# A change to a kernel

A Trainium2 kernel in Tile. Each change is traced through the code before it is run; then its result is given, and at the end why.

## The inputs

From the reference program:

~~~python
D_MODEL = 2048
BATCH = 1
SEQ = 512
DEPTH = 2
GRID_W = 64
CTX_LEN = 256
D_MIX = D_MODEL
D_CONV = D_MIX // 4
D_ATTN = D_MIX // 2
D_POOL = D_MIX // 4
N_HEADS = 8
V_DIM = D_ATTN // N_HEADS
QK_DIM = V_DIM // 2
ATTN_SCALE = QK_DIM ** -0.5
Q_BLOCK = 128
CONV_W = 3
POOL_WINDOWS = (2, 4, 8, 16)
N_POOL_GROUPS = 4
POOL_GROUP = D_POOL // N_POOL_GROUPS
ROPE_THETA = 10000.0
LN_EPS = 1e-5
RMS_EPS = 1e-5
DEEPNORM_ALPHA = (2 * DEPTH) ** 0.25
DEEPNORM_BETA = (8 * DEPTH) ** -0.25
SPLIT_SIZES = (D_CONV, D_CONV, D_CONV, D_CONV, D_ATTN, D_ATTN, D_ATTN, D_ATTN, D_POOL, D_POOL)
SPLIT_POINTS = tuple(int(s) for s in np.cumsum(SPLIT_SIZES)[:-1])
D_IN = sum(SPLIT_SIZES)
ATT_K_OFF = 4 * D_CONV + D_ATTN
ATT_V_END = 4 * D_CONV + 3 * D_ATTN
DEPTH_2 = 1
D_MIX_2 = D_MODEL
HEAD_DIM = 64
D_ATTN_2 = D_MIX_2 // 2
D_CONV_2 = D_MIX_2 - D_ATTN_2
N_Q_HEADS = D_ATTN_2 // HEAD_DIM
N_KV_HEADS = 4
GQA_GROUP = N_Q_HEADS // N_KV_HEADS
D_KV = N_KV_HEADS * HEAD_DIM
def setup_inputs(seed=0):
    out = dict(first_inputs(seed))
    for name, value in second_inputs(seed + 1).items():
        if name != "x":
            out[name + "_2"] = value
    return out
def setup_inputs(seed=0):
    import zlib
    import numpy as np
    out = dict(_drawn_inputs(seed))
    spreads = {}
    factors = {'ctx': 4.619,
     'b_mod': 6.473,
     'lam_q1': 8.0,
     'lam_k1': 8.0,
     'lam_q2': 8.0,
     'lam_k2': 8.0,
     'subln_g': 52.34,
     'pool_scale': 58.128,
     'sinks_2': 21.111,
     'rel_bias_2': 3.016}
    for name, (base, spread) in spreads.items():
        noise = np.random.default_rng([zlib.crc32(name.encode()), seed]).standard_normal(out[name].shape)
        drawn = base * np.exp(spread * noise) if base else spread * noise
        out[name] = __import__('jax').numpy.asarray(drawn.astype(out[name].dtype))
    for name, factor in factors.items():
        out[name] = (out[name] * factor).astype(out[name].dtype)
    return out
~~~

## The kernel

This version passes the check below. Parts that the changes do not touch are left out, as marked.

~~~python
import itertools
import math
from contextlib import ExitStack
import numpy as np
import concourse.bass as bass
import concourse.tile as tile
from concourse import mybir
from concourse._compat import with_exitstack
from concourse.masks import make_identity
F32 = mybir.dt.float32
F32R = mybir.dt.float32r
BF16 = mybir.dt.bfloat16
AF = mybir.ActivationFunctionType
ALU = mybir.AluOpType
AX = mybir.AxisListType
PSUM = bass.MemoryType.PSUM
DRAM = bass.MemoryType.DRAM
KT = 16
NL = 512
NCX = 256
NT = NL + NCX
D = 2048
LN_EPS = 1e-5
ALPHA_1 = 4.0 ** 0.25
ALPHA_2 = 2.0 ** 0.25
KORDER = (4, 5, 6, 7, 8, 9, 10, 11, 0, 1, 12, 13, 2, 14, 15, 3)
SWAP16 = [(j + 16) % 32 for j in range(32)]
PK = {}
_o = 0
for _n, _w in (
    ("b_mod0", 48), ("b_mod1", 48), ("b_ada", 48), ("ln_g0", 16), ("ln_g1", 16), ("ln_b0", 16),
    ("ln_b1", 16), ("conv_w0", 12), ("conv_w1", 12), ("subln0", 1), ("subln1", 1), ("psc0", 4),
    ("psc1", 4), ("cw2", 248), ("cb2", 8), ("clg2", 8), ("clb2", 8), ("bpw2", 8),
# ... lines 34 to 36 left out
PACK_W = _o
PACK_1 = PK["cw2"][0]
@with_exitstack
def mixer_stack_kernel(ctx: ExitStack, tc: tile.TileContext, a: dict, out: bass.AP):
    nc = tc.nc
    const = ctx.enter_context(tc.tile_pool(name="const", bufs=1))
    wp = ctx.enter_context(tc.tile_pool(name="wp", bufs=1))
    cp = ctx.enter_context(tc.tile_pool(name="cp", bufs=1))
    pp = ctx.enter_context(tc.tile_pool(name="pp", bufs=1, space=PSUM))
    dp = ctx.enter_context(tc.tile_pool(name="dp", bufs=1, space=DRAM))
    def pool(name, side):
        return tc.tile_pool(name=name, bufs=1, side=side, reuse_waits="tile")
    def ps_m(w=512):
        return pp.tile([128, w], F32, name="ps_m", tag="m", bufs=4)
    def ps_s():
        return pp.tile([128, 2, 512], F32, name="ps_s", tag="s", bufs=1)
    def ps_t():
        return pp.tile([128, 512], F32, name="ps_t", tag="t", bufs=1)
    def ps_v():
        return pp.tile([128, 512], F32, name="ps_v", tag="v", bufs=1)
    ident = const.tile([128, 128], F32, name="ident")
    make_identity(nc, ident)
    ones_f = wp.tile([128, 128], F32, name="ones_f", tag="wraw", bufs=4)
    nc.vector.memset(ones_f, 1.0 / 1024.0)
    ones_r = const.tile([128, 128], F32R, name="ones_r")
    nc.vector.tensor_copy(ones_r, ones_f)
    eps_t = const.tile([128, 1], F32, name="eps_t")
    nc.vector.memset(eps_t, LN_EPS)
    nhalf = const.tile([128, 1], F32, name="nhalf")
    nc.vector.memset(nhalf, -0.5)
    mone = const.tile([128, 1], F32, name="mone")
    nc.vector.memset(mone, -1.0)
    pk = const.tile([128, PACK_1], F32, name="pk")
    late = {}
    def P(name):
        o, w = PK[name]
        if o >= PACK_1:
            return late["pack"][:, o - PACK_1:o - PACK_1 + w]
        return pk[:, o:o + w]
    sink = const.tile([128, 16], F32, name="sink")
    rope_c = const.tile([128, NL], F32, name="rope_c")
    rope_s = const.tile([128, NL], F32, name="rope_s")
    subg, neglam, psc = [], [], []
    def derive_constants():
        lamv = wp.tile([128, 512], F32, name="lamv", tag="wraw", bufs=4)
        nc.sync.dma_start(lamv, a["lamv"].partition_broadcast(128))
        nc.sync.dma_start(sink, a["sinks"].partition_broadcast(128))
        for l in range(2):
            lam_init = 0.8 - 0.6 * math.exp(-0.3 * l)
            s = const.tile([128, 1], F32, name=f"subg{l}")
            nc.vector.tensor_scalar(s, P(f"subln{l}"), (1.0 - lam_init) * 0.5, None, op0=ALU.mult)
            subg.append(s)
            dots = const.tile([128, 2], F32, name=f"dots{l}")
# ... lines 90 to 95 left out
            ex = const.tile([128, 2], F32, name=f"lex{l}")
            nc.scalar.activation(ex, dots, AF.Exp)
            ng = const.tile([128, 1], F32, name=f"neglam{l}")
# ... lines 99 to 101 left out
            p = const.tile([128, 4], F32, name=f"psc{l}")
# ... lines 103 to 106 left out
    Yd = [dp.tile([128, NT], F32, name=f"yd{k}") for k in range(KT)]
    Zd = [dp.tile([128, D], F32, name=f"zd{t}") for t in range(6)]
    Gd = {n: dp.tile([1, D], F32, name=f"gd_{n}") for n in ("l0", "c0", "l1", "s", "sh_l", "sh_c")}
    EARLY = ((0, 0), (0, 1), (0, 2), (1, 0))
    PUd = {e: dp.tile([128, NT], F32, name=f"pud{e[0]}{e[1]}") for e in EARLY}
    GATES = (52, 53, 54, 55, 12, 13, 14, 15)
    PGd = [dp.tile([128, NT], F32, name=f"pgd{g}") for g in range(8)]
    def sub_lo(lo, src, hi, eng):
        eng.tensor_tensor(lo, src, hi.bitcast(F32), op=ALU.subtract)
    lo_plan = {"cycle": "P", "n": 0}
    def lo_engine():
        c = lo_plan["cycle"]
        lo_plan["n"] += 1
        return nc.gpsimd if c[lo_plan["n"] % len(c)] == "P" else nc.vector
    def load_chunk(*srcs, narrow=None):
        n = 1 if narrow else 2
        hi, lo = (
            narrow.tile([128, 512], F32R, name=f"n{x}", tag=f"n{x}", bufs=2) if narrow else
            wp.tile([128, 1024], F32R, name=f"w{x}", tag=f"w{x}", bufs=3) for x in ("hi", "lo")
        )
        for i in range(n):
            sl = slice(i * 512, (i + 1) * 512)
            raw = wp.tile([128, 512], F32, name="wraw", tag="wraw", bufs=4)
# ... lines 130 to 133 left out
    def mm3(targets, whi, wlo, first, last):
        for p, (w, part) in enumerate(((whi, 0), (whi, 1), (wlo, 0))):
            for ps, mv in targets:
                nc.tensor.matmul(ps, w, mv[part], start=(first and p == 0), stop=(last and p == 2))
    def operands(*parts, c0=0):
        return lambda k: [(ps, tuple(t[k][:, i, c0:c0 + ps.shape[-1]] for i in (0, 1))) for ps, t in parts]
    side = {"steps": iter(()), "n": 0, "late": 800}
    def along(steps, n):
        side["steps"], side["n"] = steps, n
    def advance(n):
        with tc.high_priority(offset=-side["late"]):
            for _ in range(n):
                next(side["steps"], None)
    def finish():
        advance(10 ** 4)
        side["n"] = 0
    class Unit:
        pass
    def unit_steps(w, n, movs):
        ch = None
        for k in range(KT):
            c, i = divmod(k, 8)
            if i == 0:
                ch = load_chunk(w[n, c])
            hi, lo = (t[:, i * 128:(i + 1) * 128] for t in ch)
            mm3(movs(k), hi, lo, k == 0, k == KT - 1)
    def unit(w, n, H, Hc=None):
        u = Unit()
        u.lat, u.cx = ps_m(), None
        parts = [(u.lat, H)]
        if Hc is not None:
            u.cx = ps_m(NCX)
            parts.append((u.cx, Hc))
        unit_steps(w, n, operands(*parts))
        advance(side["n"])
        return u
    def side_units(n, zero=None):
        us = [Unit() for _ in range(n)]
        cs = ps_s()
        if zero is None:
            narrow = (cs[:, 0, :NCX], cs[:, 1, :NCX], ps_t()[:, :NCX], ps_v()[:, :NCX])
        else:
            narrow = [cs[:, i // 2, (i % 2) * NCX:(i % 2 + 1) * NCX] for i in range(4)] + [ps_v()[:, :NCX]]
            for b in range(2):
                nc.tensor.matmul(cs[:, b], zero[:, :128], zero, start=True, stop=False)
        for i, u in enumerate(us):
            u.lat = ps_m() if i < 4 else ps_t()
            u.cx = narrow[i]
            u.shared = zero is not None and i < 4
        us[0].close = cs if zero is not None else None
        return us
    def side_steps(w, ns, us, H, Hc, k, ch, xp=None, zero=None):
# ... lines 186 to 201 left out
        if k == KT - 1 and us[0].close is not None:
            for b in range(2):
                nc.tensor.matmul(us[0].close[:, b], zero[:, :128], zero, start=False, stop=True)
    def silu2(dst, src, tmp):
        nc.scalar.activation(tmp, src, AF.Tanh, scale=0.5)
        nc.vector.scalar_tensor_tensor(dst, tmp, 1.0, src, op0=ALU.add, op1=ALU.mult)
    mods = {}
    def load_cvec(xp, i, tag):
        c = xp.tile([128, D], F32, name=f"ca{i}", tag=tag)
        for h in range(2):
            sl = slice(h * 1024, (h + 1) * 1024)
            nc.sync.dma_start(c[:, sl], a["cc"][i, sl].partition_broadcast(128))
        return c
    def silu_cvec(xp, c):
        t = xp.tile([128, 2, 512], F32, name="cth", tag="gjunk", bufs=1)
        for h in range(4):
            sl = slice(h * 512, (h + 1) * 512)
            nc.scalar.activation(t[:, h % 2], c[:, sl], AF.Tanh, scale=0.5)
            nc.vector.scalar_tensor_tensor(c[:, sl], t[:, h % 2], 1.0, c[:, sl], op0=ALU.add, op1=ALU.mult)
    def cvecs(xp, *idx):
        cs = [load_cvec(xp, i, f"ca{n}") for n, i in enumerate(idx)]
        for c in cs:
            silu_cvec(xp, c)
        return cs
    def new_mod(name):
        mods[name] = const.tile([128, 48], F32, name=f"mod_{name}")
    def load_gemv(xp, src, bufs):
        wm = xp.tile([128, D], F32, name="wm", tag="wm", bufs=bufs)
        nc.sync.dma_start(wm, src)
        return wm
    def dot(xp, wm, ca, dst, scale=0.5, last=False, split=False):
        if last and split:
            nc.gpsimd.tensor_tensor(wm, wm, ca, op=ALU.mult)
            nc.scalar.activation(wm, wm, AF.Copy, scale=scale, accum_out=dst)
        else:
            pr = wm if last else xp.tile([128, D], BF16, name="gjunk", tag="gjunk", bufs=1)
            nc.vector.scalar_tensor_tensor(pr, wm, scale, ca, op0=ALU.mult, op1=ALU.mult, accum_out=dst)
    def gemv(xp, src, vecs, wm_bufs=2, split=False):
        wm = load_gemv(xp, src, wm_bufs)
        for i, (ca, name, bias, n) in enumerate(vecs):
            dst = mods[name][:, n:n + 1]
            dot(xp, wm, ca, dst, last=i == len(vecs) - 1, split=split)
            nc.vector.tensor_tensor(dst, dst, P(bias)[:, n:n + 1], op=ALU.add)
    def mod_row(name, c0, dst):
        tp = ps_t()
        nc.tensor.transpose(tp[:16, :128], mods[name][:, c0:c0 + 16], ident)
        row = const.tile([16, 128], F32, name="grow", tag="gpart", bufs=1)
        nc.vector.tensor_copy(row, tp[:16, :128])
        nc.sync.dma_start(Gd[dst][0].rearrange("(r c) -> r c", r=16), row)
    def fold(name, g, b):
        m = mods[name]
        G = const.tile([128, 16], F32, name=f"G_{name}")
        B = const.tile([128, 16], F32, name=f"B_{name}")
        nc.vector.tensor_scalar(G, m[:, 16:32], 1.0, None, op0=ALU.add)
        nc.vector.tensor_tensor(B, G, b, op=ALU.mult)
        nc.vector.tensor_tensor(B, B, m[:, 0:16], op=ALU.add)
        nc.vector.tensor_tensor(G, G, g, op=ALU.mult)
        return G, B
    def rope(tp, dst, ps):
        sh = tp.tile([128, NL], F32, name="rsh", tag="rsh", bufs=1)
        nc.vector.stream_shuffle(sh, ps, SWAP16)
        nc.vector.tensor_tensor(dst, ps, rope_c, op=ALU.mult)
        nc.gpsimd.tensor_tensor(sh, sh, rope_s, op=ALU.mult)
        nc.gpsimd.tensor_tensor(dst, dst, sh, op=ALU.add)
    def evict_q(ap_, u, T):
        qr = ap_.tile([128, NT], F32, name="qr", tag="qr", bufs=1)
        rope(ap_, qr[:, :NL], u.lat)
        if u.cx is not None:
            nc.scalar.copy(qr[:, NL:], u.cx)
        Q0 = ap_.tile([128, T], F32R, name="Q0", tag="Q0", bufs=2)
        Q1 = ap_.tile([128, T], F32R, name="Q1", tag="Q1", bufs=2)
        nc.scalar.copy(Q0[0:64, :T], qr[0:64, :T])
        nc.scalar.copy(Q1[64:128, :T], qr[64:128, :T])
        sub_lo(Q0[64:128, :T], qr[0:64, :T], Q0[0:64, :T], nc.vector)
        sub_lo(Q1[0:64, :T], qr[64:128, :T], Q1[64:128, :T], nc.vector)
        return Q0, Q1
    def evict_k(ap_, u):
        kr = ap_.tile([128, NT], F32, name="qr", tag="qr", bufs=1)
        rope(ap_, kr[:, NCX:], u.lat)
        nc.scalar.copy(kr[:, :NCX], u.cx)
        KH0 = ap_.tile([128, NT], F32R, name="KH0", tag="KH0", bufs=1)
        KH1 = ap_.tile([128, NT], F32R, name="KH1", tag="KH1", bufs=1)
        KL = ap_.tile([128, NT], F32R, name="KL", tag="KL", bufs=1)
        nc.scalar.copy(KH0[0:64], kr[0:64])
        nc.scalar.copy(KH1[64:128], kr[64:128])
        nc.vector.tensor_copy(KH0[64:128], kr[0:64])
        nc.vector.tensor_copy(KH1[0:64], kr[64:128])
        sub_lo(KL[0:64], kr[0:64], KH0[0:64], nc.vector)
        sub_lo(KL[64:128], kr[64:128], KH1[64:128], nc.vector)
        return KH0, KH1, KL
    def evict_v(ap_, u, vT):
        nc.scalar.copy(vT[:, NCX:], u.lat)
        nc.scalar.copy(vT[:, :NCX], u.cx)
        Vh = ap_.tile([128, 6, 128], F32R, name="Vh", tag="Vh", bufs=1)
        Vl = ap_.tile([128, 6, 128], F32R, name="Vl", tag="Vl", bufs=1)
        for r in range(2):
            tp = ps_t()
            for i in range(3):
                kt = 3 * r + i
                nc.tensor.transpose(tp[:, i * 128:(i + 1) * 128], vT[:, kt * 128:(kt + 1) * 128], ident)
            tv = tp[:, :384].rearrange("p (k d) -> p k d", k=3)
            nc.scalar.copy(Vh[:, 3 * r:3 * r + 3], tv)
            nc.vector.tensor_tensor(
                Vl[:, 3 * r:3 * r + 3], tv, Vh[:, 3 * r:3 * r + 3].bitcast(F32), op=ALU.subtract
            )
        return Vh, Vl
    def attend(ap_, l, h, Q, K, V, SG, T):
        Q0, Q1 = Q
        KH0, KH1, KL = K
        Vh, Vl = V
        for qp in range(T // 256):
            nkt = 6 if qp < 2 else 2
            nk = nkt * 128
            ncol = nk // 2 if nkt == 6 else nk
            nch = nk // ncol
            aTh = ap_.tile([128, 6, 256], F32R, name="aTh", tag="aTh", bufs=1)
            aTl = ap_.tile([128, 6, 256], F32R, name="aTl", tag="aTl", bufs=1)
            for qi in range(2):
                q0 = qp * 256 + qi * 128
                es, ds = [], []
                for m, (Qm, KHm, r0) in enumerate(((Q0, KH0, 0), (Q1, KH1, 64))):
                    ps = ps_s()
                    for c in range(nch):
                        o = ps[:, c, :ncol]
                        nc.tensor.matmul(
                            o, Qm[:, q0:q0 + 128], KHm[:, c * ncol:(c + 1) * ncol], start=True, stop=False
                        )
                        nc.tensor.matmul(
                            o, Qm[r0:r0 + 64, q0:q0 + 128], KL[r0:r0 + 64, c * ncol:(c + 1) * ncol],
                            start=False, stop=True,
                        )
                    sv = ps[:, :nch, :ncol]
                    mx = ap_.tile([128, 1], F32, name="mx", tag="mx", bufs=4)
                    nc.vector.reduce_max(mx, sv, axis=AX.XY)
                    nb = ap_.tile([128, 1], F32, name="nb", tag="nb", bufs=4)
                    nc.vector.tensor_scalar(nb, mx, -0.125, None, op0=ALU.mult)
                    e = ap_.tile([128, NT], F32, name=f"E{m}", tag=f"E{m}", bufs=2 - m)
                    d = ap_.tile([128, 1], F32, name="dn", tag="dn", bufs=4)
                    nc.scalar.activation(
                        e[:, :nk].rearrange("p (c n) -> p c n", c=nch), sv, AF.Exp, bias=nb, scale=0.125,
                        accum_out=d,
                    )
                    r = ap_.tile([128, 1], F32, name="rd", tag="rd", bufs=4)
                    nc.vector.reciprocal(r, d)
                    es.append(e)
                    ds.append(r)
                nc.vector.tensor_tensor(ds[1], ds[1], neglam[l], op=ALU.mult)
                E0, E1 = (e[:, :nk] for e in es)
                nc.vector.tensor_scalar(E1, E1, ds[1], None, op0=ALU.mult)
                nc.vector.scalar_tensor_tensor(E0, E0, ds[0], E1, op0=ALU.mult, op1=ALU.add)
                for r in range((nkt + 2) // 3):
                    n = min(3, nkt - 3 * r)
                    tp = ps_t()
                    for i in range(n):
                        kt = 3 * r + i
                        nc.tensor.transpose(tp[:, i * 128:(i + 1) * 128], E0[:, kt * 128:(kt + 1) * 128], ident)
                    tv = tp[:, :n * 128].rearrange("p (k d) -> p k d", k=n)
                    dh = aTh[:, 3 * r:3 * r + n, qi * 128:(qi + 1) * 128]
                    dl = aTl[:, 3 * r:3 * r + n, qi * 128:(qi + 1) * 128]
                    nc.scalar.copy(dh, tv)
                    nc.vector.tensor_tensor(dl, tv, dh.bitcast(F32), op=ALU.subtract)
            ov = ps_v()
            o = ov[:, :256]
            for kt in range(nkt):
                for p, (v, t) in enumerate(((Vh, aTh), (Vh, aTl), (Vl, aTh))):
                    nc.tensor.matmul(
                        o, v[:, kt], t[:, kt], start=(kt == 0 and p == 0), stop=(kt == nkt - 1 and p == 2)
                    )
            y = SG[:, qp * 256:(qp + 1) * 256]
            nc.vector.scalar_tensor_tensor(y, o, subg[l], y, op0=ALU.mult, op1=ALU.mult)
            o2 = ap_.tile([128, 256], F32, name="o2", tag="o2", bufs=1)
            nc.scalar.square(o2, o)
            o2h = ap_.tile([128, 256], F32R, name="o2h", tag="o2h", bufs=1)
            o2l = ap_.tile([128, 256], F32R, name="o2l", tag="o2l", bufs=1)
            nc.vector.tensor_copy(o2h, o2)
            sub_lo(o2l, o2, o2h, nc.vector)
            msv = ps_v()
            ms = msv[:, :256]
            nc.tensor.matmul(ms, ones_r, o2h, start=True, stop=False)
            nc.tensor.matmul(ms, ones_r, o2l, start=False, stop=True)
            if qp == 0:
                rt = ap_.tile([128, 512], F32, name="rt", tag="rt", bufs=1)
                nc.scalar.copy(rt[:, :256], ms)
                continue
            r = slice(256, 512) if qp == 1 else slice(0, 256)
            nc.scalar.copy(rt[:, r], ms)
            n = 512 if qp == 1 else 256
            nc.scalar.activation(rt[:, :n], rt[:, :n], AF.Sqrt, bias=eps_t, scale=8.0)
            for i in range(n // 256):
                q0 = (0, 256)[i] if qp == 1 else 512
                ri = rt[:, i * 256:(i + 1) * 256]
                y = SG[:, q0:q0 + 256]
                nc.vector.reciprocal(ri, ri)
                nc.vector.tensor_tensor(y, y, ri, op=ALU.mult)
            o = 0 if qp == 1 else 512
            nc.sync.dma_start(Yd[4 + h][:, o:o + n], SG[:, o:o + n])
    def attention(ap_, l, w, H, Hc, started=None):
        cx = Hc if l == 0 else None
        T = NT if l == 0 else NL
        for h in range(8):
            if h == 0 and started:
                uq, uk, uv, ug = started
            else:
                uq = unit(w, 16 + h, H, cx)
            Q = evict_q(ap_, uq, T)
            if not (h == 0 and started):
                uk = unit(w, 24 + h, H, Hc)
            K = evict_k(ap_, uk)
            if not (h == 0 and started):
                uv = unit(w, 32 + h, H, Hc)
            vT = ap_.tile([128, NT], F32, name="vT", tag="qr", bufs=1)
            V = evict_v(ap_, uv, vT)
            if not (h == 0 and started):
                ug = unit(w, 40 + h, H, cx)
            SG = ap_.tile([128, T], F32, name="SG", tag="SG", bufs=1)
            for ps, o, n in ((ug.lat, 0, NL), (ug.cx, NL, NCX)):
                if ps is not None:
                    th = ap_.tile([128, NL], F32, name="rsh", tag="rsh", bufs=1)
                    silu2(SG[:, o:o + n], ps, th[:, :n])
            attend(ap_, l, h, Q, K, V, SG, T)
        for e in EARLY:
            if e[0] == l:
                u = unit(w, 48 + e[1], H, cx)
                t = ap_.tile([128, NT], F32, name="pu", tag="qr", bufs=1)
                nc.scalar.copy(t[:, :NL], u.lat)
                if l == 0:
                    nc.scalar.copy(t[:, NL:], u.cx)
                nc.sync.dma_start(PUd[e][:, :T], t[:, :T])
    def early_gate(xp, g):
        t = xp.tile([128, NT], F32, name="pgr", tag="pgr", bufs=1)
        nc.sync.dma_start(t, PGd[g])
        for v, (o, n) in enumerate(((0, NL), (NL, NCX))):
            nc.vector.tensor_scalar(t[:, o:o + n], t[:, o:o + n], pgb[:, v, g:g + 1], None, op0=ALU.add)
        return t
    def conv_tile(xp, l, w, j, H, cx, T):
        seqs = ((0, 0, NL), (NL, NL + 2, NCX))[:1 if cx is None else 2]
        pt = lambda u, o: u.lat if o == 0 else u.cx
        cw = P(f"conv_w{l}")
        u = unit(w, j, H, cx)
        uu = xp.tile([128, T], F32, name="uu", tag="uu", bufs=1)
        for o, vo, n in seqs:
            nc.scalar.copy(uu[:, o:o + n], pt(u, o))
        V = xp.tile([128, T + 4], F32, name="V", tag="V", bufs=1)
        u = unit(w, 8 + j, H, cx)
        yc = xp.tile([128, T], F32, name="yc", tag="yc", bufs=1)
        for o, vo, n in seqs:
            nc.vector.memset(V[:, vo:vo + 1], 0.0)
            nc.vector.memset(V[:, vo + n + 1:vo + n + 2], 0.0)
            nc.vector.tensor_tensor(V[:, vo + 1:vo + 1 + n], pt(u, o), uu[:, o:o + n], op=ALU.mult)
            y = yc[:, o:o + n]
            nc.vector.tensor_scalar(y, V[:, vo:vo + n], cw[:, j:j + 1], None, op0=ALU.mult)
            for i in (1, 2):
                nc.vector.scalar_tensor_tensor(
                    y, V[:, vo + i:vo + i + n], cw[:, 4 * i + j:4 * i + j + 1], y, op0=ALU.mult, op1=ALU.add
                )
        u = unit(w, 4 + j, H, cx)
        for o, vo, n in seqs:
            nc.vector.tensor_tensor(yc[:, o:o + n], pt(u, o), yc[:, o:o + n], op=ALU.mult)
        gate = early_gate(xp, 4 + j) if l == 0 else unit(w, 12 + j, H, cx)
        for o, vo, n in seqs:
            th = xp.tile([128, NL], F32, name="th", tag="th", bufs=2)
# ... lines 463 to 467 left out
    def pool_tile(xp, l, w, g, H, cx, T):
# ... lines 469 to 471 left out
        W = T + 16 * len(seqs)
        U = xp.tile([128, T + 32], F32, name="U", tag="V", bufs=1)
# ... lines 474 to 481 left out
        rc = xp.tile([128, T], F32, name="rc", tag="dl", bufs=1)
        nc.sync.dma_start(rc, a["rcount"][g, :T].partition_broadcast(128))
        s, step, wd = U, 1, W
        while step < win:
            wd -= step
            s2 = xp.tile([128, T + 32], F32, name="S2", tag="pgr" if step in (1, 4) else "dh", bufs=1)
            nc.gpsimd.tensor_tensor(s2[:, :wd], s[:, :wd], s[:, step:step + wd], op=ALU.add)
            s, step = s2, step * 2
        dd = xp.tile([128, T], F32, name="dd", tag="yc", bufs=1)
# ... lines 491 to 494 left out
        dh = xp.tile([128, T], F32R, name="dh", tag="dh", bufs=1)
        dl = xp.tile([128, T], F32R, name="dl", tag="dl", bufs=1)
        nc.scalar.copy(dh[:, :T], dd[:, :T])
        sub_lo(dl[:, :T], dd[:, :T], dh[:, :T], nc.gpsimd)
        pw = xp.tile([128, 128], F32, name="pw", tag="pw", bufs=1)
        nc.sync.dma_start(pw, a["pool_w"][l, g])
        ph = xp.tile([128, 128], F32R, name="ph", tag="ph", bufs=1)
        pl = xp.tile([128, 128], F32R, name="pl", tag="pl", bufs=1)
# ... lines 503 to 505 left out
        y = xp.tile([128, T], F32, name="yp", tag="yc", bufs=1)
        for o, vo, n in seqs:
            th = xp.tile([128, NL], F32, name="th", tag="th", bufs=2)
# ... lines 509 to 515 left out
    def y_tiles(pool_, name, n, tag, ks=KT):
        ts = [pool_.tile([128, 2, n], F32R, name=f"{name}{k}", tag=f"{tag}{k}") for k in reversed(range(ks))]
        return ts[::-1]
    def load_y(yp, t, o, n, k):
        raw = yp.tile([128, n], F32, name=f"yraw{n}", tag=f"yraw{n}", bufs=2)
        nc.sync.dma_start(raw, Yd[k][:, o:o + n])
        nc.scalar.copy(t[:, 0], raw)
        sub_lo(t[:, 1], raw, t[:, 0], nc.gpsimd if k % 2 else nc.vector)
        return t[:, 0], t[:, 1]
    def w_out_group(rp, w, Y, toks, res, gate, alpha, bufs=4, raw=False):
        n = len(toks)
        rs = [rp.tile([128, D], F32, name="r", tag="r", bufs=bufs) for _ in toks]
        st = [rp.tile([128, 4, 6], F32, name="bst", tag="bst", bufs=6) for _ in toks]
        for cc in range(4):
# ... lines 530 to 534 left out
            gt = rp.tile([128, 512], F32, name="gt", tag="gt", bufs=1)
# ... lines 536 to 554 left out
        for i in range(n):
            mv = rp.tile([128, 2], F32, name="mv", tag="mv", bufs=6)
            nc.vector.bn_aggr(mv, st[i])
            rstd = rp.tile([128, 1], F32, name="rstd", tag="rstd", bufs=6)
            nc.vector.tensor_scalar(rstd, mv[:, 1:2], LN_EPS, None, op0=ALU.add)
            nc.gpsimd.tensor_tensor(rstd, rstd, nhalf, op=ALU.pow)
            if raw:
                nm = rp.tile([128, 1], F32, name="nm", tag="nm", bufs=6)
# ... lines 563 to 568 left out
    def make_h(rp, rs, H, G, B, c0=0):
        n = len(rs)
        for k in range(KT):
# ... lines 572 to 574 left out
            hf = rp.tile([128, 512], F32, name="hf", tag="hf", bufs=2)
# ... lines 576 to 581 left out
    def res_dram(rp, src):
        def f(row, cc):
            t = rp.tile([128, 512], F32, name="xr", tag="xr", bufs=3)
            nc.sync.dma_start(t, src[row * 128:(row + 1) * 128, cc * 512:(cc + 1) * 512])
            return t
        return f
    def res_norm(rp, l):
        cache = {}
        def f(row, cc):
            sl = slice(cc * 512, (cc + 1) * 512)
            if cc not in cache:
                ts = []
                for nm in ("ln_g", "ln_b"):
                    t = rp.tile([128, 512], F32, name=f"x{nm}", tag=f"x{nm}", bufs=1)
# ... lines 596 to 599 left out
            t = rp.tile([128, 512], F32, name="xr", tag="xr", bufs=3)
# ... lines 601 to 605 left out
    L, R = "left", "right"
    es_h = ExitStack()
    hp = es_h.enter_context(pool("h0", L))
    H = [hp.tile([128, 2, NL], F32R, name=f"h0_{k}") for k in range(KT)]
    Hc = [cp.tile([128, 2, NCX], F32R, name=f"hc0_{k}", tag=f"c{k}") for k in range(KT)]
# ... lines 611 to 614 left out
    pgb = const.tile([128, 2, 8], F32, name="pgb")
    w0 = a["w_in"][0]
    halves = (("l0", 0, NL, H), ("c0", NL, NCX, Hc))
    with pool("start", R) as sp:
# ... lines 619 to 623 left out
        def split_h(k, hf, i, eng):
            nm, o, n, dst = halves[i]
            nc.scalar.copy(dst[k][:, 0], hf[:, o:o + n])
            sub_lo(dst[k][:, 1], hf[:, o:o + n], dst[k][:, 0], eng)
        zf = sp.tile([128, 512], F32, name="zf")
        nc.vector.memset(zf, 0.0)
        zero = sp.tile([128, 512], F32R, name="zero")
        nc.vector.tensor_copy(zero, zf)
        for p, (g0, n) in enumerate(((0, 5), (5, 3))):
            z = zero if n > 4 else None
            ns, us, ch = GATES[g0:g0 + n], side_units(n, z), []
            for k in range(KT):
                if p == 0:
                    wm = wms.pop() if wms else load_gemv(sp, a["w_mod"][0][16 + k], 3)
                    xr = sp.tile([128, NT], F32, name="xT", tag="xT", bufs=2)
                    nc.sync.dma_start(xr[:, :NL], a["xT"][k])
                    nc.sync.dma_start(xr[:, NL:], a["ctxT"][k])
                    hf = sp.tile([128, NT], F32, name="hf0", tag="hf0", bufs=2)
                    s1 = [sp.tile([128, 1], F32, name=f"s1{i}", tag=f"s1{i}", bufs=3) for i in range(2)]
                    def scale(i):
                        if k == 0 and i == 1:
                            silu_cvec(sp, cc_)
                        dot(sp, wm, (cl, cc_)[i], s1[i], last=i == 1, split=k % 2 == 1)
                        b = P("b_mod0")[:, 16 + k:17 + k]
                        nc.vector.tensor_scalar(s1[i], s1[i], b, 1.0, op0=ALU.add, op1=ALU.add)
                    def rows(i):
                        nm, o, n, dst = halves[i]
                        nc.scalar.activation(hf[:, o:o + n], xr[:, o:o + n], AF.Copy, scale=s1[i])
                        split_h(k, hf, i, nc.vector)
# ... lines 653 to 658 left out
            for g, u in enumerate(us):
                pg = sp.tile([128, NT], F32, name="pg", tag="xT", bufs=2)
                nc.scalar.copy(pg[:, :NL], u.lat)
                nc.vector.tensor_copy(pg[:, NL:], u.cx)
                nc.sync.dma_start(PGd[g0 + g], pg)
        ns, us, ch = (16, 24, 32, 40), side_units(4), []
        for k in range(KT):
            hf = sp.tile([128, NT], F32, name="hf0", tag="hf0", bufs=2)
            for i, (nm, o, n, dst) in enumerate(halves):
                nc.vector.scalar_tensor_tensor(
                    hf[:, o:o + n], dst[k][:, 0].bitcast(F32), mods[nm][:, k:k + 1], dst[k][:, 1].bitcast(F32),
                    op0=ALU.add, op1=ALU.add,
                )
                split_h(k, hf, i, nc.gpsimd if k % 2 == 0 else nc.vector)
            side_steps(w0, ns, us, H, Hc, k, ch)
        derive_constants()
        mod_row("l0", 0, "sh_l")
        mod_row("c0", 0, "sh_c")
    def dots(xp, vecs, scale, srcs, dst, bufs, pool_every=0):
        n = len(srcs)
        for q in range(4):
            sl = slice(q * 512, (q + 1) * 512)
            vs = []
            for v, src in enumerate(vecs):
                t = xp.tile([128, 512], F32, name=f"gv{v}", tag=f"gv{v}", bufs=1)
                if isinstance(src, str):
                    nc.sync.dma_start(t, Gd[src][0, sl].partition_broadcast(128))
                else:
                    nc.sync.dma_start(t, a["cc"][src, sl].partition_broadcast(128))
                    th = xp.tile([128, 512], F32, name="gw", tag="gw", bufs=bufs)
                    nc.scalar.activation(th, t, AF.Tanh, scale=0.5)
                    nc.vector.scalar_tensor_tensor(t, th, 1.0, t, op0=ALU.add, op1=ALU.mult)
                vs.append(t)
            part = dst
            if q:
                t = const.tile([128, 2, 32], F32, name="gpart", tag="gpart", bufs=1)
                part = [t[:, v] for v in range(len(vs))]
            for i, src in enumerate(srcs):
                w = xp.tile([128, 512], F32, name="gw", tag="gw", bufs=bufs)
                nc.sync.dma_start(w, src[:, sl])
                for v, t in enumerate(vs):
                    if pool_every and (i * len(vs) + v) % pool_every == 0:
                        pr = xp.tile([128, 512], F32, name="gpr", tag="gj", bufs=1)
                        nc.gpsimd.tensor_tensor(pr, w, t, op=ALU.mult)
                        nc.scalar.activation(pr, pr, AF.Copy, scale=scale, accum_out=part[v][:, i:i + 1])
                        continue
                    junk = xp.tile([128, 512], F32, name="gpr", tag="gj", bufs=1)
                    nc.vector.scalar_tensor_tensor(
                        junk, w, scale, t, op0=ALU.mult, op1=ALU.mult, accum_out=part[v][:, i:i + 1]
                    )
                yield
            if q:
                for d, p in zip(dst, part):
                    nc.vector.tensor_tensor(d[:, :n], d[:, :n], p[:, :n], op=ALU.add)
    def mod_dots(xp, names, vecs, w, bias, n0, n1, bufs=2, pool_every=0):
        dst = [mods[nm][:, n0:n1] for nm in names]
        yield from dots(xp, vecs, 0.5, [w[i] for i in range(n0, n1)], dst, bufs, pool_every)
        for d in dst:
            nc.vector.tensor_tensor(d, d, P(bias)[:, n0:n1], op=ALU.add)
    def mod_dots1(xp, l, n0, n1, bufs=2, pool_every=0):
        return mod_dots(xp, (f"l{l}", f"c{l}"), (0, 1), a["w_mod"][l], f"b_mod{l}", n0, n1, bufs, pool_every)
    def mod_dots2(xp, n0, n1, bufs=2, pool_every=0):
        return mod_dots(xp, ("s",), (2,), a["w_ada"][0], "b_ada", n0, n1, bufs, pool_every)
    with pool("attn0", R) as ap_:
        along(itertools.chain(
            dots(ap_, ("sh_l", "sh_c"), 1.0, [a["w_gateT"][g] for g in range(8)], [pgb[:, 0], pgb[:, 1]], 2, 1),
            mod_dots1(ap_, 0, 32, 48, 2, 1),
        ), 3)
        attention(ap_, 0, w0, H, Hc, started=us)
        finish()
    steps = [(kind, int(j)) for kind, j in (x.split() for x in
             ("conv 0", "pool 0", "conv 1", "pool 1", "conv 2", "pool 2", "pool 3", "conv 3"))]
    es_y = ExitStack()
    raw_pool = []
    def branch(xp, l, H, cx, T, steps):
        for kind, j in steps:
            (conv_tile if kind == "conv" else pool_tile)(xp, l, a["w_in"][l], j, H, cx, T)
    def early_y(l, n):
        yp = es_y.enter_context(pool(f"y{l}a", (R, L)[l]))
        raw_pool.append(yp)
        return [load_y(yp, yp.tile([128, 2, NL], F32R, name=f"y{l}_{k}"), 0, NL, k) for k in KORDER[:n]]
    def late_y(l, Y):
        yp = es_y.enter_context(pool(f"y{l}b", (R, L)[l]))
        ks = KORDER[len(Y):]
        ts = [yp.tile([128, 2, NL], F32R, name=f"y{l}_{k}") for k in reversed(ks)]
        return Y + [load_y(raw_pool[-1], t, 0, NL, k) for k, t in zip(ks, reversed(ts))]
    xp = es_h.enter_context(pool("conv0", L))
    branch(xp, 0, H, Hc, NT, steps[:1])
    mod_row("l0", 32, "l0")
    mod_row("c0", 32, "c0")
    Y = early_y(0, 6)
    with pool("dots1", R) as gp:
        along(mod_dots1(gp, 1, 0, 20, 4), 10)
        branch(xp, 0, H, Hc, NT, steps[1:])
        finish()
    es_h.close()
    Y = late_y(0, Y)
    lo_plan["cycle"] = "PD"
    es_r = ExitStack()
    rp = es_r.enter_context(pool("r0", L))
    new_mod("s")
    along(mod_dots1(rp, 1, 20, 32, 4), 2)
    rs = w_out_group(rp, a["w_out"][0], Y, [(t, t) for t in range(4)], res_dram(rp, a["x"]), "l0", ALPHA_1)
    finish()
    F_l1 = fold("l1", P("ln_g0"), P("ln_b0"))
    F_c1 = fold("c1", P("ln_g0"), P("ln_b0"))
    es_y.close()
    es_h = ExitStack()
    hp = es_h.enter_context(pool("h1", R))
    H = [hp.tile([128, 2, NL], F32R, name=f"h1_{k}") for k in range(KT)]
    make_h(rp, rs, H, *F_l1)
    for t in range(4):
        nc.sync.dma_start(Zd[t], rs[t])
    Yc = [load_y(rp, t, NL, NCX, k) for k, t in zip(KORDER, y_tiles(cp, "yc0_", NCX, "c"))]
    along(mod_dots2(rp, 0, 8, 4), 1)
    rs = w_out_group(rp, a["w_out"][0], Yc, [(0, 0), (1, 1)], res_dram(rp, a["ctx"]), "c0", ALPHA_1)
    finish()
    Hc = [cp.tile([128, 2, NCX], F32R, name=f"hc1_{k}", tag=f"c{k}") for k in range(KT)]
    make_h(rp, rs, Hc, *F_c1)
    es_r.close()
    lo_plan["cycle"] = "P"
    with pool("attn1", L) as ap_:
        along(mod_dots2(ap_, 8, 40, 2, 1), 4)
        attention(ap_, 1, a["w_in"][1], H, Hc)
        finish()
    xp = es_h.enter_context(pool("conv1", R))
    branch(xp, 1, H, None, NL, steps[:1])
    with pool("gemv1", L) as gp:
        cl, cs = cvecs(gp, 0, 2)
        todo = [(a["w_mod"][1][n], [(cl, "l1", "b_mod1", n)]) for n in range(32, 48)]
        todo += [(a["w_ada"][0][n], [(cs, "s", "b_ada", n)]) for n in range(40, 48)]
        for i in range(4):
            for src, vecs in todo[6 * i:6 * i + 6]:
                gemv(gp, src, vecs)
            branch(xp, 1, H, None, NL, steps[i + 1:i + 2])
        mod_row("l1", 32, "l1")
        mod_row("s", 32, "s")
        F_s = fold("s", P("ln_g1"), P("ln_b1"))
    es_y = ExitStack()
    Y = early_y(1, 10)
    branch(xp, 1, H, None, NL, steps[5:])
    es_h.close()
    Y = late_y(1, Y)
    lo_plan["cycle"] = "PD"
    es_r = ExitStack()
    rp = es_r.enter_context(pool("r1", R))
    Ha = [cp.tile([128, 2, 256], F32R, name=f"h2a_{k}", tag=f"c{k}") for k in range(KT)]
    rs = w_out_group(rp, a["w_out"][1], Y, [(0, 0), (1, 1)], res_norm(rp, 0), "l1", ALPHA_1)
    make_h(rp, rs, Ha, *F_s)
    for t in range(2):
        nc.sync.dma_start(Zd[t], rs[t])
    rs = w_out_group(rp, a["w_out"][1], Y, [(2, 2), (3, 3)], res_norm(rp, 0), "l1", ALPHA_1)
    es_y.close()
    es_h = ExitStack()
    hp = es_h.enter_context(pool("h2", L))
    H = [hp.tile([128, 2, NL], F32R, name=f"h2_{k}") for k in range(KT)]
    make_h(rp, rs, H, *F_s, c0=256)
    for t in range(2):
        nc.sync.dma_start(Zd[2 + t], rs[t])
    w2 = a["w_in_2"]
    first = (28, 20, 29, 21)
    begun = {n: ps_m() for n in first}
    for n in first:
        unit_steps(w2, n, operands((begun[n][:, :256], Ha)))
    for n in first:
        unit_steps(w2, n, operands((begun[n][:, 256:], H), c0=256))
    for k in range(KT):
        nc.scalar.copy(H[k][:, :, :256], Ha[k].bitcast(F32))
    es_r.close()
    def proj(n):
        return begun[n] if n in begun else unit(w2, n, H).lat
    lo_plan["cycle"] = "P"
    acc = [cp.tile([128, NL], F32, name=f"acc{j}", tag=f"c{j}") for j in range(8)]
    es_s = ExitStack()
    sgp = es_s.enter_context(pool("sgc", R))
    late["pack"] = sgp.tile([128, PACK_W - PACK_1], F32, name="pack2")
    nc.sync.dma_start(late["pack"], a["pack"][:, PACK_1:])
    cw2 = P("cw2")
    nc.vector.tensor_scalar(cw2, cw2, 0.5, None, op0=ALU.mult)
    SGC = []
    def gate_tile(j):
        ps = proj(36 + j)
        t = (rope_c, rope_s)[j] if j < 2 else (sgp if j < 4 else yp).tile([128, NL], F32, name=f"sgc{j}")
        silu2(t, ps, t)
        SGC.append(t)
    with pool("attn2", R) as ap_:
        def ct(name, bufs=1, dt=F32, w=NL):
            return ap_.tile([128, w], dt, name=name, tag=name, bufs=bufs)
        def glu_tile(j):
            ps = proj(28 + j)
            th = ct("gth")
            nc.scalar.activation(th, ps, AF.Tanh, scale=0.5)
            ps = proj(20 + j)
            U = ct("gu", 2)
            nc.vector.scalar_tensor_tensor(U, th, 1.0, ps, op0=ALU.add, op1=ALU.mult)
            A = acc[j]
            wj = lambda i: cw2[:, i * 8 + j:i * 8 + j + 1]
            nc.vector.tensor_scalar(A, U, wj(30), P("cb2")[:, j:j + 1], op0=ALU.mult, op1=ALU.add)
            for i in range(29, -1, -1):
                s = 30 - i
                nc.vector.scalar_tensor_tensor(
                    A[:, s:], U[:, :NL - s], wj(i), A[:, s:], op0=ALU.mult, op1=ALU.add
                )
        glu_tile(0)
        glu_tile(1)
        KH = [cp.tile([128, NL], F32R, name=f"kh2_{g}", tag=f"c{8 + g}") for g in range(4)]
        KL = [cp.tile([128, NL], F32R, name=f"kl2_{g}", tag=f"c{12 + g}") for g in range(4)]
        VH = [ap_.tile([128, 4, 128], F32R, name=f"vh2_{g}") for g in range(4)]
        VL = [ap_.tile([128, 4, 128], F32R, name=f"vl2_{g}") for g in range(4)]
        for j in range(2):
            ps = proj(8 + j)
            kf = ct("kf")
            nc.scalar.copy(kf, ps)
            for s in range(2):
                g, r = 2 * j + s, 64 * s
                src = kf[r:r + 64]
                nc.scalar.copy(KH[g][0:64], src)
                nc.scalar.copy(KH[g][64:128], src)
                sub_lo(KL[g][0:64], src, KH[g][r:r + 64], nc.vector)
                sub_lo(KL[g][64:128], src, KH[g][r:r + 64], nc.vector)
        for j in range(2):
            ps = proj(10 + j)
            kf = ct("kf")
            nc.scalar.copy(kf, ps)
            tp = ps_t()
            for t in range(4):
                nc.tensor.transpose(tp[:, t * 128:(t + 1) * 128], kf[:, t * 128:(t + 1) * 128], ident)
            tv = tp.rearrange("p (t d) -> p t d", t=4)
            for s in range(2):
                g = 2 * j + s
                src = tv[:, :, 64 * s:64 * s + 64]
                for e in range(2):
                    dst = slice(64 * e, 64 * e + 64)
                    nc.scalar.copy(VH[g][:, :, dst], src)
                    nc.vector.tensor_tensor(VL[g][:, :, dst], src, VH[g][:, :, dst].bitcast(F32), op=ALU.subtract)
        mask = ap_.tile([128, 256], F32, name="mask")
        nc.sync.dma_start(mask, a["mask"])
        def band_tile(j):
            g = j // 2
            ps = proj(j)
            qf = ct("kf")
            nc.scalar.copy(qf, ps)
            QE, QO = ct("QE", 2, F32R), ct("QO", 2, F32R)
            nc.scalar.copy(QE[0:64], qf[0:64])
            nc.scalar.copy(QO[64:128], qf[64:128])
            sub_lo(QE[64:128], qf[0:64], QE[0:64], nc.vector)
            sub_lo(QO[0:64], qf[64:128], QO[64:128], nc.vector)
            ps = proj(12 + j)
            SG, th = ct("SG2", 2), ct("gth")
            silu2(SG, ps, th)
            bt = ap_.tile([128, 2, 256], F32, name="bt", tag="bt", bufs=2)
            nc.sync.dma_start(bt, a["bias"][j])
            nc.gpsimd.tensor_tensor(bt, bt, mask[:, None, :].to_broadcast([128, 2, 256]), op=ALU.add)
            sk = sink[:, 2 * j:2 * j + 2]
            y = ct("y2", 2)
            for b in range(4):
# ... lines 915 to 927 left out
                E = ap_.tile([128, 2, 256], F32, name="E2", tag="E2", bufs=2)
# ... lines 929 to 931 left out
                sm = ap_.tile([128, 8], F32, name="sm", tag="sm", bufs=4)
# ... lines 933 to 968 left out
            nc.sync.dma_start(Yd[j][:, :NL], y)
        def channel_mean(src):
            ps = ps_m()
            for j in range(8):
                x = src(j)
                sh, sl_ = ct("sh", 1, F32R), ct("sl", 1, F32R)
                nc.scalar.copy(sh, x)
                sub_lo(sl_, x, sh, nc.vector)
                nc.tensor.matmul(ps, ones_r, sh, start=(j == 0), stop=False)
                nc.tensor.matmul(ps, ones_r, sl_, start=False, stop=(j == 7))
            return ps
        def squared(j):
            sq = ct("gu", 2)
            nc.scalar.square(sq, acc[j])
            return sq
        def norm_mean():
            mean = channel_mean(lambda j: acc[j])
            for j in range(8):
                nc.vector.tensor_tensor(acc[j], acc[j], mean, op=ALU.subtract)
        def norm_scale():
            var = channel_mean(squared)
            rt = ct("rt")
            nc.scalar.activation(rt, var, AF.Sqrt, bias=eps_t)
            nc.vector.reciprocal(rt, rt)
            for j in range(8):
                A, th = acc[j], ct("gth")
                nc.vector.tensor_tensor(A, A, rt, op=ALU.mult)
                nc.vector.tensor_scalar(
                    A, A, P("clg2")[:, j:j + 1], P("clb2")[:, j:j + 1], op0=ALU.mult, op1=ALU.add
                )
                silu2(A, A, th)
# ... lines 1000 to 1009 left out
    with pool("y2", R) as yp:
        Y = [load_y(yp, t, 0, NL, k) for k, t in enumerate(y_tiles(yp, "y2_", NL, "y", 8))]
# ... lines 1012 to 1016 left out
        VC = []
        for j in range(8):
            vh = cp.tile([128, NL], F32R, name=f"vch{j}", tag=f"c{8 + j}")
            vl = vp.tile([128, NL], F32R, name=f"vcl{j}")
# ... lines 1021 to 1023 left out
        for j in range(8):
# ... lines 1025 to 1029 left out
            pw = yp.tile([128, NL], F32, name="pw2", tag="yraw512", bufs=2)
            nc.vector.tensor_scalar(pw, ps, 0.5, P("bpw2")[:, j:j + 1], op0=ALU.mult, op1=ALU.add)
            nc.vector.scalar_tensor_tensor(pw, pw, 0.5, SGC[j], op0=ALU.mult, op1=ALU.mult)
            if j < 4:
                yh, yl = (cp.tile([128, NL], F32R, name=f"yc2{j}{i}", tag=f"c{2 * j + i}") for i in (0, 1))
            else:
                yh, yl = (yp.tile([128, NL], F32R, name=f"yc2{j}{i}") for i in (0, 1))
# ... lines 1037 to 1043 left out
        for nm in ("ln_g_2", "ln_b_2"):
            t = rp.tile([128, D], F32, name=nm)
# ... lines 1046 to 1066 left out
def _layout(v):
    f = np.float32
    feat = lambda t: np.ascontiguousarray(t.reshape(-1, 128).T)
    def w_units(w, nk):
        return np.ascontiguousarray(
            w.reshape(nk // 8, 8, 128, -1, 128).transpose(3, 0, 2, 1, 4)
        ).reshape(-1, nk // 8, 128, 1024)
    def w_rows(w, order=range(16)):
        w = w.reshape(16, 128, 2048)[list(order)]
        return np.ascontiguousarray(w.reshape(8, 2, 128, 4, 512).transpose(3, 0, 2, 1, 4)).reshape(4, 8, 128, 1024)
# ... lines 1077 to 1082 left out
    a["w_mod"] = np.ascontiguousarray(v["w_mod"].transpose(0, 2, 1)).reshape(2, 48, 128, 2048)
    a["w_ada"] = np.ascontiguousarray(v["w_ada_2"].transpose(0, 2, 1)).reshape(1, 48, 128, 2048)
    a["w_in"] = np.stack([w_units(v["w_in"][l], 16) for l in range(2)])
    a["w_gateT"] = np.ascontiguousarray(
# ... lines 1087 to 1097 left out
    parts = {
        "b_mod0": feat(v["b_mod"][0]), "b_mod1": feat(v["b_mod"][1]), "b_ada": feat(v["b_ada_2"][0]),
        "cw2": feat(v["conv_w_2"][0]), "cb2": feat(v["conv_b_2"][0]), "clg2": feat(v["conv_ln_g_2"][0]),
        "clb2": feat(v["conv_ln_b_2"][0]), "bpw2": feat(v["b_pw_2"][0]),
# ... lines 1102 to 1134 left out
def kernel(**inputs):
# ... lines 1136 to 1139 left out
    for name, arr in _layout({k: np.asarray(x) for k, x in inputs.items()}).items():
        arr = np.ascontiguousarray(arr)
        arrays[f"in_{name}_dram"] = arr
        aps[name] = nc.dram_tensor(
            f"in_{name}_dram", arr.shape, mybir.dt.from_np(arr.dtype), kind="ExternalInput"
        ).ap()
    out = nc.dram_tensor("out_0_dram", (512, 2048), F32, kind="ExternalOutput").ap()
# ... lines 1147 to 1151 left out
~~~

## The check

Each version is built for the chip and then run in the instruction-level simulator with its race detector on. The run must end, and the outputs must be finite and agree with the reference within bounds. A version can fail by a data race, a semaphore race, a deadlock, NaN or inf, wrong values, a read of memory that it has not written, or a refusal by the build. The simulator fills memory that was never written with NaN and refuses most reads of bytes that still belong to an earlier tile. Tile gives a tile its slot at its first write; tiles of one tag take their slots in the order in which the code first writes them, while other ready work may be reordered; a deadlock over slots is found when the kernel is built.

## Change 1, to the kernel above

~~~diff
--- before.py
+++ after.py
@@ -335,7 +335,7 @@
                     nc.vector.reduce_max(mx, sv, axis=AX.XY)
                     nb = ap_.tile([128, 1], F32, name="nb", tag="nb", bufs=4)
                     nc.vector.tensor_scalar(nb, mx, -0.125, None, op0=ALU.mult)
-                    e = ap_.tile([128, NT], F32, name=f"E{m}", tag=f"E{m}", bufs=2 - m)
+                    e = ap_.tile([128, NT], F32, name=f"E{m}", tag=f"E{m}", bufs=2 - m if l == 0 else 1)
                     d = ap_.tile([128, 1], F32, name="dn", tag="dn", bufs=4)
                     nc.scalar.activation(
                         e[:, :nk].rearrange("p (c n) -> p c n", c=nch), sv, AF.Exp, bias=nb, scale=0.125,
@@ -778,7 +778,6 @@
     es_r.close()
     lo_plan["cycle"] = "P"
     with pool("attn1", L) as ap_:
-        along(mod_dots2(ap_, 8, 40, 2, 1), 4)
         attention(ap_, 1, a["w_in"][1], H, Hc)
         finish()
     xp = es_h.enter_context(pool("conv1", R))
~~~

### Trace

1. The hunks, without judgement.
   - Hunk 1, `attend`: tag `E0` in an attention pool keeps `bufs=2` for l == 0 and gets one slot for l == 1. `E1` stays at one slot. The shape is [128, 768] F32 and no PSUM bank changes.
   - Hunk 2: the line `along(mod_dots2(ap_, 8, 40, 2, 1), 4)` goes. It touched tags `gv0`, `gw`, `gj` in pool `attn1`, tag `gpart` in `const`, and `mods["s"][:, 8:40]`.

2. Precedence in hunk 1: `2 - m if l == 0 else 1` parses as `(2 - m) if l == 0 else 1`. For l=0 this gives 2 and 1 as before; for l=1 it gives 1 and 1. Pools `attn0` and `attn1` are distinct, so no tag sees two different `bufs` values. Growth is negative: 3072 bytes per partition fewer, plus the vanished dot tiles.

3. Can one `E0` slot deadlock in layer 1? At qp=0, qi=0, m=0 the Exp writes E0 first, then m=1 writes E1. `scalar_tensor_tensor(E0, E0, ds[0], E1, ...)` combines them, and two rounds of three transposes read E0 (nkt=6). At qi=1 the m=0 Exp needs E0 released, which needs those six transposes. They need `ps_t`, whose release is the copy to `aTh` and the subtraction to `aTl`, both belonging to qi=0. If the qi=1, m=0 score matmuls go ahead on TensorE, they need `ps_s`, which was freed by the qi=0, m=1 Exp and its max; they complete without E0. Nothing from qi=0 waits on qi=1. At the middle trip qp=1, qi=0 the same chain holds; T=512 in layer 1, so qp=1 is last. Closed: all readers of the old E0 are written before the next E0.

4. What does `side` hold during `attention(ap_, 1, ...)` now? The previous `finish()` ran `advance(10 ** 4)` and set `side["n"] = 0`. Each `unit` calls `advance(0)`, an empty range. The `finish()` after attention calls `next(side["steps"], None)` on an exhausted generator, which returns None. No stray work and no exception.

5. Waits that leave with the block: those on its `gw` loads, Pool products, ScalarE accumulations and Vector additions. All concern its own tiles. `gpart` is a one-slot tag and is still used by `mod_row`; its next tile is simply the one from `mod_row("l1", 32, "l1")`. Closed.

6. Who writes `mods["s"]` now? `new_mod("s")` makes a [128, 48] F32 tile in `const`, with no initialising write.
   - `along(mod_dots2(rp, 0, 8, 4), 1)` covers n0=0, n1=8: `dst = mods["s"][:, 0:8]`. `finish()` drains it, so columns 0 to 7 are written.
   - In `gemv1`, `todo += [(a["w_ada"][0][n], [(cs, "s", "b_ada", n)]) for n in range(40, 48)]`: the first writes column 40, the middle 44, the last 47.
   - The other `todo` entries write `l1`, columns 32 to 47. Four trips of six take all 24 entries.
   The removed call was the only printed writer of columns 8 to 39. Could the left-out parts write them? The partly hidden functions called between `new_mod("s")` and the reads are layer work under other names; their bodies are partly unseen and are not guessed at. The printed ranges 0–8, 8–40 and 40–48 tile the 48 columns exactly, leaving a hole of 32.

7. Who reads the hole? `mod_row("s", 32, "s")` runs `nc.tensor.transpose(tp[:16, :128], mods[name][:, c0:c0 + 16], ident)` over columns 32 to 47. Of these 32 to 39 are unwritten and 40 to 47 are written. Then `fold("s", ...)` reads `m[:, 16:32]`, all unwritten, and `m[:, 0:16]`, whose second half is unwritten. These feed `make_h(rp, rs, Ha, *F_s)` and hence the second block.

8. Could those bytes hold finite leftovers? `const` is opened first, stays open throughout and the tile has its own name with one slot. Nothing printed shares it. The bytes were never written, so they carry the NaN fill. The same unwritten bytes are both the unwritten-memory fault and the origin of any NaN.

9. Weighing: the `E0` change is sound in layer 1. The missing side work leaves `mods["s"][:, 8:40]` without a writer, and its readers remain on every schedule. The expected first failure is the read of unwritten columns by `fold("s", ...)`; NaN on the way is the same fault seen one step later.

Verdict before the run: it reads memory that it has not written, or goes out of bounds (chance of passing: 2 in 100).

### Result

The version read memory that it had not written, or went out of bounds.

~~~text
RuntimeError: Attempt to read data for sbuf tensor mod_s_12323 (id: 2104) accessed memory that's uninitialized
~~~

## Trying a fix

Step 6 found the fault: `mod_s_12323` in the message is the `const` tile `mod_s`, whose columns 8 to 39 lost their only printed writer. The `gemv1` list already fills columns 40 to 47 before both readers, so it takes the missing 32 and attention stays free of side work.

~~~diff
--- before.py
+++ after.py
@@ -786,7 +786,7 @@
         cl, cs = cvecs(gp, 0, 2)
         todo = [(a["w_mod"][1][n], [(cl, "l1", "b_mod1", n)]) for n in range(32, 48)]
-        todo += [(a["w_ada"][0][n], [(cs, "s", "b_ada", n)]) for n in range(40, 48)]
+        todo += [(a["w_ada"][0][n], [(cs, "s", "b_ada", n)]) for n in range(8, 48)]
         for i in range(4):
-            for src, vecs in todo[6 * i:6 * i + 6]:
+            for src, vecs in todo[14 * i:14 * i + 14]:
                 gemv(gp, src, vecs)
             branch(xp, 1, H, None, NL, steps[i + 1:i + 2])
~~~

The list holds 16 + 40 = 56 entries, and four trips of 14 take them all before `mod_row("s", 32, "s")` and `fold`. Each entry keeps the existing `gemv` path and its two `wm` slots, so no tile or space is added. The fp32 sums run over 2048 terms at once, as columns 40 to 47 already do. A second fault hidden behind the first is the main remaining risk, and a small one. Chance of passing: 93 in 100.

The patched version passed the check.

The run confirms that computing the 32 columns in `gemv1` cures the fault and that the whole version, with one `E0` slot in layer 1, passes; it was not run on a chip. The slot hunk was not tested alone. Given up is the overlap of this work with attention, which the change had removed already. Chaining `mod_dots2(rp, 8, 40, 4)` after `mod_dots2(rp, 0, 8, 4)` may be another place to mend; it was not run.

## Why change 1 failed

The check refuses most reads of never-written memory, and that memory is filled with NaN while the outputs must be finite, so each column of `mods["s"]` needs a writer before whichever of `mod_row("s", 32, "s")` and `fold("s", ...)` reads it. Before the change the removed generator gave columns 8 to 39 theirs, and `finish()` after attention drained it ahead of both readers. The message names no reader; it is likely one of these two calls.

A chip would be harmed too, by the code: part of the second block's shift and gate, and all of its scale, would come from whatever bytes lay there (not run).

The trace in hindsight. The trace's forecast and its cause were right. Steps 6 and 7 decided it, by tiling 48 columns as 0–8, 8–40 and 40–48 and then listing the readers.

Step 5 is false where it says of the removed waits "All concern its own tiles": at q = 0 the accumulations go straight into `mods["s"][:, 8:40]`, and the later adds write there as well, so the waits of that tile's readers on these writes went too.

Step 6 left open whether an unseen line writes the hole; the message shows that at least part of it stays unwritten. The single `E0` slot of step 3 neither deadlocked nor gave wrong values in the patched version, which kept that line and passed.

To carry over. When a change removes background work started with `along`, list the ranges each remaining writer covers in the shared result tile before each read, and compare them with what the readers take, here `mod_row` and `fold`. If the work moves to another loop, check that the loop's slices cover the longer list.
